# A change to a kernel

A Trainium2 kernel in Tile. Each change is traced through the code before it is run; then its result is given, and at the end why.

## The inputs

From the reference program:

~~~python
D_MODEL = 1024
BATCH = 1
SEQ = 1024
DEPTH = 2
DEC_BATCH = 1
DEC_SEQ = 256
PAST_LEN = 128
HEAD_DIM = 64
A_HEADS = 4
A_VDIM = 2 * HEAD_DIM
B_HEADS = 4
C_HEADS = 4
MEM_TOKENS = 256
GRID_W = 64
NA_ROWS = 8
NA_COLS = 16
T5_BUCKETS = 32
T5_MAX_DIST = 128
Q_BLOCK = 128
D_FF = 2816
CONV_WIDTH = 3
EPS = 1e-6
A_QK = A_HEADS * HEAD_DIM
A_V = A_HEADS * A_VDIM
B_W = B_HEADS * HEAD_DIM
C_W = C_HEADS * HEAD_DIM
MIX_WIDTH = A_V + B_W + C_W
IN_SPLITS = (A_QK, A_QK, A_QK, A_QK, A_V, B_W, B_W, B_W, C_W)
IN_WIDTH = 4 * A_QK + A_V + 3 * B_W + C_W
kernel_name = 'hymba_diff_natten_mem_encoder'
_drawn_inputs = setup_inputs
def setup_inputs(seed: int = 0) -> dict:
    key = jax.random.key(seed)
    ks = jax.random.split(key, 32)
    nrm = jax.random.normal
    f32 = jnp.float32
    def gain(k, shape):
        return 1.0 + 0.02 * nrm(k, shape, f32)
    return {
        'x_prompt': nrm(ks[0], (BATCH, SEQ, D_MODEL), f32),
        'x_sample': nrm(ks[1], (DEC_BATCH, DEC_SEQ, D_MODEL), f32),
        'mem_prompt': nrm(ks[2], (BATCH, MEM_TOKENS, D_MODEL), f32),
        'mem_sample': nrm(ks[3], (DEC_BATCH, MEM_TOKENS, D_MODEL), f32),
        'norm1_g': gain(ks[4], (DEPTH, D_MODEL)),
        'w_in': nrm(ks[5], (DEPTH, D_MODEL, IN_WIDTH), f32) * D_MODEL ** -0.5,
        'qn_a': gain(ks[6], (DEPTH, HEAD_DIM)),
        'kn_a': gain(ks[7], (DEPTH, HEAD_DIM)),
        'lam_q1': 0.1 * nrm(ks[8], (DEPTH, HEAD_DIM), f32),
        'lam_k1': 0.1 * nrm(ks[9], (DEPTH, HEAD_DIM), f32),
        'lam_q2': 0.1 * nrm(ks[10], (DEPTH, HEAD_DIM), f32),
        'lam_k2': 0.1 * nrm(ks[11], (DEPTH, HEAD_DIM), f32),
        'subln_g': gain(ks[12], (DEPTH, A_VDIM)),
        'rel_bias': 0.5 * nrm(ks[13], (T5_BUCKETS, A_HEADS), f32),
        'qn_b': gain(ks[14], (DEPTH, HEAD_DIM)),
        'kn_b': gain(ks[15], (DEPTH, HEAD_DIM)),
        'na_bias': 0.5 * nrm(ks[16], (DEPTH, B_HEADS, 2 * NA_ROWS - 1, 2 * NA_COLS - 1), f32),
        'mem_g': gain(ks[17], (DEPTH, D_MODEL)),
        'w_mem_kv': nrm(ks[18], (DEPTH, D_MODEL, 2 * C_W), f32) * D_MODEL ** -0.5,
        'qn_c': gain(ks[19], (DEPTH, HEAD_DIM)),
        'kn_c': gain(ks[20], (DEPTH, HEAD_DIM)),
        'w_out': nrm(ks[21], (DEPTH, MIX_WIDTH, D_MODEL), f32) * MIX_WIDTH ** -0.5,
        'norm2_g': gain(ks[22], (DEPTH, D_MODEL)),
        'w_up': nrm(ks[23], (DEPTH, D_MODEL, 2 * D_FF), f32) * D_MODEL ** -0.5,
        'conv_w': nrm(ks[24], (DEPTH, CONV_WIDTH, 2 * D_FF), f32) * CONV_WIDTH ** -0.5,
        'conv_b': 0.01 * nrm(ks[25], (DEPTH, 2 * D_FF), f32),
        'w_down': nrm(ks[26], (DEPTH, D_FF, D_MODEL), f32) * D_FF ** -0.5,
    }
def setup_inputs(seed=0):
    import zlib
    import numpy as np
    out = dict(_drawn_inputs(seed))
    spreads = {}
    factors = {'qn_a': 4.185,
     'kn_a': 4.14,
     'lam_q1': 2.99,
     'subln_g': 3.866,
     'qn_b': 8.0,
     'kn_b': 8.0,
     'mem_g': 8.0,
     'qn_c': 8.0,
     'kn_c': 8.0,
     'norm2_g': 3.002,
     'conv_b': 5.872}
    for name, (base, spread) in spreads.items():
        noise = np.random.default_rng([zlib.crc32(name.encode()), seed]).standard_normal(out[name].shape)
        drawn = base * np.exp(spread * noise) if base else spread * noise
        out[name] = __import__('jax').numpy.asarray(drawn.astype(out[name].dtype))
    for name, factor in factors.items():
        out[name] = (out[name] * factor).astype(out[name].dtype)
    return out
~~~

## The kernel

This version passes the check below. Parts that the changes do not touch are left out, as marked.

~~~python
import itertools
import math
from contextlib import ExitStack
import numpy as np
import concourse.bass as bass
import concourse.tile as tile
from concourse import mybir
from concourse._compat import with_exitstack
F32 = mybir.dt.float32
F32R = mybir.dt.float32r
I32 = mybir.dt.int32
AF = mybir.ActivationFunctionType
# ... lines 13 to 18 left out
KD = 8
# ... lines 20 to 29 left out
V_N1, V_N2, V_NM, V_QK, V_SUB, V_CONV = 0, 16, 32, 48, 60, 62
# ... lines 31 to 33 left out
CH = ((256, 4, 0, 0), (512, 2, 0, 2), (512, 2, 512, 6))
# ... lines 35 to 56 left out
):
# ... lines 58 to 63 left out
    pool = ctx.enter_context(tc.tile_pool(name="slots", bufs=NSLOT))
# ... lines 65 to 67 left out
    pp1 = ctx.enter_context(tc.tile_pool(name="pp1", bufs=4, space=PSUM))
    dram = ctx.enter_context(tc.tile_pool(name="scratch", bufs=1, space=DRAM))
    def slot(shape=(1024,), dt=F32, n="s"):
# ... lines 71 to 78 left out
        return pp1.tile([128, *shape], F32, tag="p1", name=nm(n))
# ... lines 80 to 176 left out
    def norm_sq(acc, t, i):
        s = slot(t.shape[1:], n="sq")
        act(out=flat(s), in_=flat(t), func=AF.Square)
        def half(x):
            a = x.shape[1] // 2
            dve.tensor_tensor(out=x[:, 0:a], in0=x[:, 0:a], in1=x[:, a:2 * a], op=OP.add)
            return x[:, 0:a]
        def add():
            x = s
            if t.shape[1] == 4 or i == 3:
                x = half(s)
            if not acc:
                acc.append(x)
            else:
                (pol if now else dve).tensor_tensor(out=acc[0], in0=acc[0], in1=x, op=OP.add)
                if t.shape[1] == 4 or i == 2:
                    acc[0] = half(acc[0])
        now = i == 1 and t.shape[1] == 2
        if now:
            add()
        return (lambda: None) if now else add
    def norm_a(xt):
        acc = []
        for i, t in enumerate(xt):
            norm_sq(acc, t, i)()
        return acc
    def norm_root(acc, T, r=None):
        nt = T // 128
        ps = P1(n="pn")
        x = acc[0][:, 0]
# ... lines 207 to 219 left out
    def norm_parts(xt, st, T, g0, hs, ls, every=4):
        rs = []
        def tile(i):
            def f():
                t = xt[i]
# ... lines 225 to 233 left out
                hs.append(h)
                ls.append(lo)
            return f
        return [lambda: rs.append(norm_spread(st(), T))] + [tile(i) for i in range(len(xt))]
    def norm_stat(acc, T, rs):
        nt = T // 128
        st = norm_root(acc, T, rs)
# ... lines 241 to 248 left out
    def gain_tile(t, i, g0, hs, ls, beside=False):
        a = t.shape[1]
        h, lo = slot(t.shape[1:], F32R, n="hh"), slot(t.shape[1:], F32R, n="hl")
        g = [vcol(g0 + a * i + j) for j in range(a)]
        if beside:
            y = slot(t.shape[1:], n="xg")
            for j in range(a):
                act(out=y[:, j], in_=t[:, j], func=AF.Copy, scale=g[j])
            copy(flat(h), flat(y))
            pol.tensor_tensor(out=flat(lo), in0=flat(y), in1=f32(flat(h)), op=OP.subtract)
        else:
            for j in range(a):
                act(out=h[:, j], in_=t[:, j], func=AF.Copy, scale=g[j])
            for j in range(a):
                dve.scalar_tensor_tensor(out=lo[:, j], in0=t[:, j], scalar=g[j], in1=f32(h[:, j]),
                                         op0=OP.mult, op1=OP.subtract)
        hs.append(h)
        ls.append(lo)
    def gain_split(xt, g0):
        hs, ls = [], []
        for i, t in enumerate(xt):
            gain_tile(t, i, g0, hs, ls)
# ... lines 271 to 325 left out
    def lambdas():
# ... lines 327 to 331 left out
        dve.tensor_reduce(out=e[:, 0:4], in_=pr.rearrange("p a b c -> p (a b) c"), op=OP.add, axis=AX.X)
# ... lines 333 to 377 left out
    def mem_norm(l):
# ... lines 379 to 383 left out
        def sq():
            d["acc"] = norm_a(d["mt"])
        def stat():
            d["spread"] = norm_stat(d["acc"], 512, rsx[:, l, 10:14])
# ... lines 388 to 390 left out
    def mem_products(l, due):
# ... lines 392 to 394 left out
        for i in range(2):
# ... lines 396 to 400 left out
            sq.append(qk_square(ps, 512))
# ... lines 402 to 434 left out
    def load_x(src, c):
        T, a, _, i0 = CH[c]
        ts = []
        for i in range(KD // a):
            t = slot((a, T), n="x")
            dma(out=flat(t), in_=src[i0 + i])
            ts.append(t)
# ... lines 442 to 445 left out
    def v_units(l, u, g, H, c):
# ... lines 447 to 450 left out
        def unit(tp):
            ps = []
            def f():
                ps.append(P1((2, 256), n="pv"))
                for t in range(2):
                    for k in range(KD):
                        wh, wl = g[k // 4]
                        t1 = 128 * (2 * tp + t)
                        ah, al = fk(H[0], c, k)[:, t1:t1 + 128], fk(H[1], c, k)[:, t1:t1 + 128]
# ... lines 460 to 462 left out
            def e():
                if not vt:
                    vt.append(slot((4, 256), n="vt"))
# ... lines 466 to 475 left out
    def v_begin(l, H):
        g = v_get(l, 2)
        units = v_units(l, 2, g, H, 0)
        units[0][0]()
        early[l] = (g, units)
    def projections(l, H, er, hook):
# ... lines 482 to 484 left out
        def due(at, f):
            later.append((at, next(count), f))
# ... lines 487 to 497 left out
        for c in range(3):
            for i, u in enumerate(us):
                if len(g) == i:
                    g.append(v_get(l, u))
                hook("v", 2 * c + i)
                units = v_units(l, u, g[i], H, c) if c or i or not begun else begun[1]
# ... lines 504 to 517 left out
        for i, (name, p, kind) in enumerate(COLS):
# ... lines 519 to 525 left out
            grp["z"].append(z)
            for c in (1, 0, 2):
                T, _, t0, _ = CH[c]
                ps = P1(n="pc")
                for k in range(KD):
                    mm3(ps[:, :T], wh[:, k], wl[:, k], fk(H[0], c, k), fk(H[1], c, k), k == 0, k == KD - 1)
# ... lines 532 to 571 left out
        for c in range(3):
            hook("v", 8 + c)
            for k, (f, e) in enumerate(v_units(l, 1, g, H, c)):
# ... lines 575 to 592 left out
    def pipe(steps, filler):
        ticks = {}
        for t, st in enumerate(steps):
            for place, lag, f in st:
                ticks.setdefault(t + lag, []).append((place, t, f))
# ... lines 598 to 609 left out
    def softmax4(st, src, p):
        dve.tensor_reduce(out=st[:, 0:4], in_=src, op=OP.min, axis=AX.X)
        for i in range(4):
            expo(p[:, i], src[:, i], st[:, i:i + 1], st[:, 4 + i:5 + i])
    def panel_step(qk, bias, v_ap, osb):
        d = {}
        def s0():
# ... lines 617 to 628 left out
            dve.tensor_reduce(out=st[:, 0:4], in_=src, op=OP.min, axis=AX.X)
# ... lines 630 to 652 left out
    def c_steps(l, osb, S):
# ... lines 654 to 687 left out
        for p in range(2):
# ... lines 689 to 691 left out
            for qb in range(0, 8, 2):
# ... lines 693 to 695 left out
                st.append(panel_step(qk, None, v_ap(0), lambda p=p, qb=qb: osb[6 + p][0][:, qb:qb + 2, :]))
# ... lines 697 to 699 left out
            st.append(panel_step(qk, None, v_ap(1), lambda p=p: osb[6 + p][1]))
            out.append((prep(p), st))
        return out
    def b_step(i, p, osb, S):
# ... lines 704 to 711 left out
        def s0():
# ... lines 713 to 715 left out
            for hd in range(2):
# ... lines 717 to 728 left out
                d["p"].append(s)
# ... lines 730 to 733 left out
        def s1():
            d["at"] = []
            for hd in range(2):
# ... lines 737 to 746 left out
                d["at"].append(at)
            if nkt == 5:
                for hd in range(2):
                    dve.tensor_copy(d["at"][hd][0:64, 4], p5[0:64, hd])
# ... lines 751 to 762 left out
    def b_steps(l, osb, S):
        def prep(p):
            r = {}
            cp = dve.tensor_copy if p else copy
            def load(hd, i):
                def f():
# ... lines 769 to 778 left out
                    if i == 0:
# ... lines 780 to 784 left out
                        S["bt", p].append((bt, bi))
# ... lines 786 to 788 left out
            def split(hd, i):
                def f():
                    t = r.pop((hd, i))
                    if i == 0:
# ... lines 793 to 795 left out
                        S["bs", p].append(sp)
# ... lines 797 to 803 left out
        for p in range(2):
# ... lines 805 to 812 left out
            out.append((prep(p), st))
        return out
    def a_step(l, h, qb, osb, S):
# ... lines 816 to 818 left out
        def half(c):
            st = d["st"]
            H = S["a", h]
            q, (kh, kl) = H["q"][c], H["k"][c]
# ... lines 823 to 826 left out
            d["p"].append(p)
            m, bl = st[:, c:c + 1], st[:, 2 + c:3 + c]
            ml, mr = st[:, 4 + c:5 + c], st[:, 6 + c:7 + c]
            if hi < 1024:
                dve.tensor_reduce(out=mr, in_=ps[:, hi:], op=OP.min, axis=AX.X)
            if lo:
                dve.tensor_reduce(out=ml, in_=ps[:, :lo], op=OP.min, axis=AX.X)
# ... lines 834 to 872 left out
    def a_sample(l, h, osb, S):
        d = {}
        def s0():
            st = stats()
            H = S["a", h]
            sp, kl, tb = H["sp"], H["skl"], S["tb"][h // 2][:, h % 2]
# ... lines 879 to 916 left out
    def a_prep(l, h, osb, S):
        p, r0 = h // 2, 64 * (h % 2)
        H = S["a", h] = {"q": [None, None], "k": [None, None]}
        r = {}
        cp = copy if h else dve.tensor_copy
        def load_s():
# ... lines 923 to 935 left out
            H["vs"] = vs
        def split_s():
# ... lines 938 to 942 left out
            H.update(sp=sp, skl=kl)
        def load(n):
            def f():
                if n == "q1":
                    H["va"] = slot((8, 128), n="va")
                    dma(out=H["va"], in_=vd[l][p][2:10, :, 128 * (h % 2):128 * (h % 2) + 128].rearrange("t p n -> p t n"))
# ... lines 949 to 951 left out
        def split(n):
            def f():
# ... lines 954 to 956 left out
                H[n[0]][int(n[1]) - 1] = x[0] if n[0] == "q" else x
# ... lines 958 to 995 left out
    def out_pieces(l, stage, MIX, X, src):
# ... lines 997 to 999 left out
        def piece(gi, c, m0, nm_):
            T, a, _, i0 = CH[c]
            def f():
# ... lines 1003 to 1012 left out
                if X[c][m // a] is None:
                    X[c][m // a] = slot((a, T), n="x")
                    dma(out=flat(X[c][m // a]), in_=src[i0 + m // a])
                x = X[c][m // a][:, m % a:m % a + nm_]
# ... lines 1017 to 1024 left out
                if stage < 2 and (m + nm_) % a == 0:
                    xt, i = X[c][m // a], i0 + m // a
                    X[c][m // a] = None
                    stores.append(lambda: dma(out=xd[i], in_=flat(xt)))
# ... lines 1029 to 1031 left out
        for gi in range(n):
            for c in range(3):
                for m0 in range(0, nmc, 2 if c == 0 else 1):
                    pieces.append((gi, c, piece(gi, c, m0, 2 if c == 0 else 1)))
        return pieces
    def ff_up(H, w):
        wh, wl = w_view(w, 8)
        z = {}
        def piece(c, k0, k1):
            def f():
# ... lines 1042 to 1049 left out
                for k in range(k0, k1):
                    mm3(o, wh[:, k], wl[:, k], fk(H[0], c, k), fk(H[1], c, k), k == 0, k == KD - 1)
# ... lines 1052 to 1056 left out
    def ff_conv(l, t, z, a, s):
        w0, w1, w2, b = [vcol(V_CONV + (l * 44 + t) * 4 + i) for i in range(4)]
        out = []
        for acc, c, n in ((a, 1, 1024), (s, 0, 256)):
            def src(c=c):
                return z[0][:, :256] if c == 0 else flat(z[1])
            def f(acc=acc, n=n, src=src):
                act(out=acc, in_=src(), func=AF.Identity, scale=w1, bias=b)
                dve.scalar_tensor_tensor(out=acc[:, 1:n], in0=src()[:, 0:n - 1], scalar=w0, in1=acc[:, 1:n],
                                         op0=OP.mult, op1=OP.add)
            def g(acc=acc, n=n, src=src):
                dve.scalar_tensor_tensor(out=acc[:, 0:n - 1], in0=src()[:, 1:n], scalar=w2, in1=acc[:, 0:n - 1],
# ... lines 1069 to 1071 left out
    def ff_act(av, sv, ag, sg, au, silu=False):
        out = []
        for a, g, n in ((av, ag, 1024), (sv, sg, 256)):
# ... lines 1075 to 1082 left out
            out.append(f)
# ... lines 1084 to 1104 left out
    def ff_down(X, *parts):
        out = []
        for c in range(3):
            T, a, t0, _ = CH[c]
            def step(c, m0, n, T=T, a=a, t0=t0):
                def f():
# ... lines 1111 to 1117 left out
                    x = X[c][m0 // a][:, m0 % a:m0 % a + n]
# ... lines 1119 to 1123 left out
    def layer(l, H, er, hook, tail):
        S = {"tb": [None, None]}
# ... lines 1126 to 1143 left out
        projections(l, H, er, hk)
        mark(nc, f"att{l}")
        MIX = [[[None] * (KD // CH[c][1]) for c in range(3)] for _ in range(2)]
        X = [[None] * (KD // CH[c][1]) for c in range(3)]
# ... lines 1148 to 1150 left out
        for h in range(4):
            steps.append(a_sample(l, h, osb, S))
            steps += [a_step(l, h, qb, osb, S) for qb in range(8)]
        at = {}
        def on(t, f):
            at.setdefault(t, []).append(f)
# ... lines 1157 to 1171 left out
        add(t_a + 3, lambda: [(2600, f) for _, _, f in out_pieces(l, 0, MIX, X, xin if l == 0 else xd)])
# ... lines 1173 to 1186 left out
        add(ta[2] + 6, lambda: [(1300, f) for _, _, f in out_pieces(l, 1, MIX, X, xd)])
        last = {}
        def drop():
# ... lines 1190 to 1194 left out
            last["p"] = out_pieces(l, 2, MIX, X, xd)
# ... lines 1196 to 1219 left out
        def nb(c):
            H2[0][c], H2[1][c] = [], []
            return norm_parts(X[c], lambda: st[c], CH[c][0], V_N2 + 8 * l, H2[0][c], H2[1][c], 4)
# ... lines 1223 to 1225 left out
        for c in (1, 2):
            for i in range(len(X[c])):
                X[c][i] = slot((CH[c][1], CH[c][0]), n="x")
                dma(out=flat(X[c][i]), in_=xd[CH[c][3] + i])
# ... lines 1230 to 1233 left out
        at = {5: fin[:1], 6: fin[1:], 10: [lambda: nr(1)], 13: n1[:2], 14: n1[2:3],
              15: [lambda: w_ahead(2, 1)] + n1[3:4], 17: n1[4:]}
        i = 0
        adds = []
        for c in (1, 2, 0):
            mine = [f for _, cc, f in pcs if cc == c]
            st[c] = []
            per = len(mine) // len(X[c])
            for k, f in enumerate(mine):
# ... lines 1243 to 1245 left out
                if k % per == per - 1:
                    adds.append(norm_sq(st[c], X[c][k // per], k // per))
# ... lines 1248 to 1258 left out
        for j in range(NFF):
# ... lines 1260 to 1273 left out
            else:
# ... lines 1275 to 1280 left out
                dn = ff_down(X, (wd, au_prev))
# ... lines 1282 to 1299 left out
        dn = ff_down(X, (wd, au_prev))[:12]
        pv, zv = ff_up(H2, w_get(l, t0, 1, 1))
        au = {}
        cv, ac = ff_conv(l, j, zv, av, sv), ff_act(av, sv, ag, sg, au, True)
        for i, f in enumerate(pv[8:] + pv[:8]):
            f()
            if i == 1:
                pend += cv[2:] + ac[1:]
            flush(1)
            if i > 1 and len(dn) > 6:
                dn.pop(0)()
        pend += ff_end(l, j, zv, av, ag, au)
        wd2 = w_get(l, G_FF + 3 * (NFF - 1) + 2, 4, 1)
        late = ff_down(X, (wd2, au))[:12] + ff_down(X, (wd, au_prev), (wd2, au))[12:]
        while len(pend) > 4:
            flush(1)
        for i, f in enumerate(late[:4]):
            flush(1)
            f()
            tail(X, 0, i)
            if dn:
                dn.pop(0)()
        for f in dn:
            f()
        for i, f in enumerate(late[4:]):
            f()
            tail(X, 1 + i // 8, i % 8)
    with tc.manual_schedule():
        dma(out=vc, in_=vec)
        X = [[]]
        for k in range(2):
            t = slot((4, 256), n="x")
            dma(out=flat(t), in_=xin[k])
            X[0].append(t)
            w_load()
        prologue()
        to_sel = constants()
        w_ahead(0, 4)
        X += [load_x(xin, c) for c in (1, 2)]
        state = {}
        def fresh():
            state["H"] = [[[] for _ in range(3)] for _ in range(2)]
            state["er"], state["spread"] = slot(n="er"), {}
            state["acc"] = [[] for _ in range(3)]
        def stat1(c, l):
            T, _, t0, _ = CH[c]
            b0 = (0, 2, 6)[c]
            state["spread"][c] = norm_stat(state["acc"][c], T, rsx[:, l, b0:b0 + T // 128])
        def rows(c):
            state["spread"].pop(c)(state["er"], ROW[c])
        def tables(what, i, l):
            if what == "v":
                if i == 0:
                    state["mem"] = mem_norm(l)
                if i in (0, 3, 4, 5):
                    state["mem"][(0, 3, 4, 5).index(i)]()
                if i == 3 or i == 5:
                    w_ahead(i // 2, 1)
            if what == "stat":
                stat1(i, l)
            if what == "col" and i == 0:
                na_rows(l)
            if what == "col" and 6 <= i < 10:
                na_load(l, i - 6)
            if what == "col" and 8 <= i < 12:
                na_mask(l, i - 8)
            if what == "col" and i in (1, 2, 3):
                rows(i - 1)
        def hook0(what, i):
            if what == "v" and i < 3:
                c = i
                if c:
                    for k, t in enumerate(X[c]):
                        gain_tile(t, k, V_N1, state["H"][0][c], state["H"][1][c])
                state["acc"][c] = norm_a(X[c])
            if (what, i) == ("col", 3):
                lambdas()
                t5_load()
            if (what, i) == ("col", 5):
                t5_table()
            tables(what, i, 0)
# ... lines 1381 to 1386 stand in the diff
                        dma(out=yout[CH[c][3] + i // 2], in_=flat(X[c][i // 2]))
                    return
                if (c, i) == (0, 0):
                    fresh()
                while late:
                    late.pop(0)()
# ... lines 1393 to 1400 stand in the diff
                        v_begin(l + 1, state["H"])
            return tail
        def hook1(what, i):
            tables(what, i, 1)
        fresh()
        for l in range(L):
            if l == 0:
                for k, t in enumerate(X[0]):
                    gain_tile(t, k, V_N1, state["H"][0][0], state["H"][1][0])
                    w_split(dve)
                to_sel()
            layer(l, state["H"], state["er"], (hook0, hook1)[l], make_tail(l))
def _layout(inputs):
    a = {k: np.asarray(v) for k, v in inputs.items()}
    f = np.float32
    def feat(xp, xs):
        out = np.empty((10, 128, 1024), f)
        xs = xs.T.reshape(2, 4, 128, 256).transpose(0, 2, 1, 3)
        out[0:2] = xs.reshape(2, 128, 1024)
        for c in range(2):
            xc = xp[512 * c:512 * c + 512].T.reshape(4, 2, 128, 512).transpose(0, 2, 1, 3)
            out[2 + 4 * c:6 + 4 * c] = xc.reshape(4, 128, 1024)
        return out
    xin = feat(a["x_prompt"][0], a["x_sample"][0])
    mem = np.concatenate([a["mem_prompt"][0], a["mem_sample"][0]], 0)
    memin = mem.T.reshape(4, 2, 128, 512).transpose(0, 2, 1, 3).reshape(4, 128, 1024)
    def col(w, c):
        return w[:, c:c + 128].reshape(8, 128, 128).transpose(1, 0, 2).reshape(128, 1024)
    def vunit(w, c):
        return w[:, c:c + 256].reshape(2, 4, 128, 256).transpose(0, 2, 1, 3).reshape(2, 128, 1024)
    gran = np.empty((L, NG, 128, 1024), f)
    for l in range(L):
        wi = a["w_in"][l]
        for u, c in enumerate((1024, 1280, 2048)):
            gran[l, 2 * u:2 * u + 2] = vunit(wi, c)
        base = {"q1": 0, "q2": 256, "k1": 512, "k2": 768, "qb": 1536, "kb": 1792, "qc": 2304}
        for i, (name, p, _) in enumerate(COLS):
            gran[l, G_COL + i] = col(wi, base[name] + 128 * p)
        wo = a["w_out"][l].reshape(8, 128, 8, 128)
        for g0, n, nmc, ks in OUT_ST:
            for g in range(n):
                w = wo[list(ks)][:, :, g * nmc:g * nmc + nmc]
                gran[l, G_OUT + g0 + g] = w.transpose(1, 2, 0, 3).reshape(128, 1024)
        for j in range(NFF):
            gran[l, G_FF + 3 * j] = col(a["w_up"][l], 128 * j)
            gran[l, G_FF + 3 * j + 1] = col(a["w_up"][l], 2816 + 128 * j)
            gran[l, G_FF + 3 * j + 2] = a["w_down"][l][128 * j:128 * j + 128]
        gran[l, G_MEM] = col(a["w_mem_kv"][l], 0)
        gran[l, G_MEM + 1] = col(a["w_mem_kv"][l], 128)
        gran[l, G_MEM + 2:G_MEM + 4] = vunit(a["w_mem_kv"][l], 256)
    vec = np.zeros((128, VEC_W), f)
    for l in range(L):
        vec[:, V_N1 + 8 * l:V_N1 + 8 * l + 8] = a["norm1_g"][l].reshape(8, 128).T
        vec[:, V_N2 + 8 * l:V_N2 + 8 * l + 8] = a["norm2_g"][l].reshape(8, 128).T
        vec[:, V_NM + 8 * l:V_NM + 8 * l + 8] = a["mem_g"][l].reshape(8, 128).T
        for i, n in enumerate(("qn_a", "kn_a", "qn_b", "kn_b", "qn_c", "kn_c")):
            vec[:, V_QK + 6 * l + i] = np.tile(a[n][l], 2)
        vec[:, V_SUB + l] = a["subln_g"][l]
        for t in range(44):
            o = V_CONV + (l * 44 + t) * 4
            vec[:, o:o + 3] = a["conv_w"][l][:, 128 * t:128 * t + 128].T
            vec[:, o + 3] = a["conv_b"][l][128 * t:128 * t + 128]
    lamv = np.stack([a["lam_q1"], a["lam_q2"], a["lam_k1"], a["lam_k2"]])
    cst = np.zeros((128, CST_W), f)
    cst[:, C_ID:C_ID + 128] = np.eye(128)
    cst[:, C_ONE:C_ONE + 128] = 1.0
    cols = np.arange(64)
    lo = np.clip(cols - 8, 0, 48)
    win = (cols[None, :] >= lo[:, None]) & (cols[None, :] < lo[:, None] + 16)
    cst[:, C_MASK:C_MASK + 64] = np.tile(np.where(win, 0.0, BIG), (2, 1))
    for i in range(4):
        for hd in range(2):
            cst[64 * hd:64 * hd + 64, C_SUM + 70 + hd] = 1.0
            for r in (0, 32, 64, 96):
                cst[r + 2 * i + hd, C_BC + 128 * i + 64 * hd:C_BC + 128 * i + 64 * hd + 64] = 1.0
    onehot = np.zeros((32, 512), f)
    for n in range(512):
        rp = n - 255
        m = abs(rp)
        b = m if m < 8 else 7 + sum(m >= t for t in (8, 12, 16, 23, 32, 46, 64, 91))
# ... lines 1481 to 1485 left out
def kernel(**inputs):
# ... lines 1487 to 1493 left out
    for name in _INS:
        x = np.ascontiguousarray(laid[name])
        arrays[f"in_{name}_dram"] = x
        args.append(nc.dram_tensor(f"in_{name}_dram", x.shape, _mybir.dt.from_np(x.dtype), kind="ExternalInput").ap())
    args.append(nc.dram_tensor("out_0_dram", (10, 128, 1024), F32, kind="ExternalOutput").ap())
# ... lines 1499 to 1506 left out
~~~

## The check

Each version is built for the chip and then run in the instruction-level simulator with its race detector on. The run must end, and the outputs must be finite and agree with the reference within bounds. A version can fail by a data race, a semaphore race, a deadlock, NaN or inf, wrong values, a read of memory that it has not written, or a refusal by the build. The simulator fills memory that was never written with NaN and refuses most reads of bytes that still belong to an earlier tile. Tile gives a tile its slot at its first write; tiles of one tag take their slots in the order in which the code first writes them, while other ready work may be reordered; a deadlock over slots is found when the kernel is built. The race detector takes semaphore waits and drains, with what follows from them, as order. Queue order serves between TensorE's matmuls and transposes, except in the row-tile case below; on another engine it does not order a compute instruction's write after an earlier compute instruction's read, whatever the distance. It also counts as data races, when nothing orders them, two engines on one PSUM bank and 32-partition quadrant, reads included; two matmuls from different row tiles of one tiling mode into one bank and quadrant; and two Pool instructions in which different Q7 cores both read or both write the same 16 partitions, the cores being counted from each operand's start partition. A wait on an engine's compute instruction covers its earlier compute instructions. Most reads of SBUF or PSUM bytes last written under another tensor's name are refused, padding included.

## Change 1, to the kernel above

~~~diff
--- before.py
+++ after.py
@@ -1381,6 +1381,9 @@
         def make_tail(l):
             last = l == L - 1
             late = []
+            def begin(c, k):
+                gain_tile(X[c][k], k, V_N1 + 8 * (l + 1), state["H"][0][c], state["H"][1][c], c > 0)
+                late.append(norm_sq(state["acc"][c], X[c][k], k))
             def tail(X, c, i):
                 if last:
                     if i % 2 == 1:
@@ -1393,8 +1396,7 @@
                 if i % 2 == 1:
                     k = i // 2
                     dma(out=xd[CH[c][3] + k], in_=flat(X[c][k]))
-                    gain_tile(X[c][k], k, V_N1 + 8 * (l + 1), state["H"][0][c], state["H"][1][c], c > 0)
-                    late.append(norm_sq(state["acc"][c], X[c][k], k))
+                    begin(c, k)
                     if (c, i) == (2, 7):
                         late.pop()()
                     if (c, i) == (1, 7):
~~~

### Trace

1. Hunk one adds `begin(c, k)` inside `make_tail`: it calls `gain_tile` on `X[c][k]`, writing tiles of the `slots` pool into `state["H"]`, and appends `norm_sq(state["acc"][c], X[c][k], k)` to `late`. Hunk two replaces those two calls in `tail` by `begin(c, k)`. No PSUM bank, semaphore or DRAM index is named anew.

2. Names first. `c`, `k` are parameters of `begin`; `l`, `late` and `state` are closures with the same objects as before. `late` is still popped by `late.pop(0)()` and `late.pop()()`, so order and count stay. That part is neutral.

3. Which `X` does `begin` read? The old lines stood in `def tail(X, c, i)`, whose parameter is the list passed by `tail(X, 0, i)` in `layer`, the second-half result. `begin` has no such parameter and stands beside `tail`, not in it. Its `X` resolves to the enclosing function's, set by `X = [[]]`, `X[0].append(t)` and `X += [load_x(xin, c) for c in (1, 2)]`. `layer` binds its own local `X`. So `begin` reads the tiles loaded from `xin` at the start, while `dma(out=xd[...], in_=flat(X[c][k]))` one line above still uses the parameter.

4. Do indices and shapes hold? Trips, only for l = 0 since `last` returns for l = 1: first (0,1) gives k = 0, tile (4, 256); middle (1,3) gives k = 1, tile (2, 512); last (2,7) gives k = 3. The outer lists have 2, 4 and 4 tiles of these shapes. No index error, and ScalarE, VectorE and GpSimd operands are legal SBUF ones as before. The fault is not a Python or operand refusal.

5. What would the numbers be if the reads went through? Layer 1's `H` and `acc` would come from the layer input rather than from layer 0's output, while the residual in `xd` is right. Finite, and far from the reference. Whether the program gets that far depends on storage.

6. Lifetime of the outer tiles. Before the change their last reads are the `gain_tile` and `norm_a(X[c])` calls of `hook0` and the ones for `X[0]` before `layer(0)`; `out_pieces(l, 0, MIX, X, xin if l == 0 else xd)` loads the input again from DRAM, so nothing else uses them. After it, their last accessors are the end of layer 0. A tile is released after all its accessors, so 2 + 4 + 4 = 10 slots stay occupied through attention, output products and the whole feed-forward part.

7. Is there room for 10 more? `NSLOT` is on a left-out line, so the exact total cannot be formed. A ceiling can: a default slot is 1024 fp32 = 4 KiB, and the Trainium skill's SBUF page gives about 208 KiB usable per partition on trn2, hence at most 52 slots with nothing else in SBUF.

8. Demand in the feed-forward loop. The layer's `X` holds 10 tiles, live from their loads to `tail`. `H2` high and low hold 20, read by `ff_up` up to the last j. With the outer ten, 40 of 52 are pinned, leaving 12 even before constants, `vc` and other pools. In that loop there also live: the up-projection granule's high and low (2), those of the two down granules `wd` and `wd2` around the end (4), `av`, `ag` (2), `au_prev` and `au` products and prefetched weights. Their sizes are partly unprinted, but 8 plus these reaches or passes 12.

9. The code's own shape agrees: `X[c][m // a] = None` with `stores.append` spills residual tiles between output stages, and they are loaded again. Such spilling suggests slots are scarce rather than ten being spare.

10. What does a shortage do? A new tile's first write needs a slot; the slots wanted belong to outer tiles whose release needs `gain_tile` and `norm_sq` of `tail`, which stand behind that write and need the feed-forward result. The wait closes on itself: a slot cycle, found at build. Could the slot instead be handed over and a stale tile read? Release follows the late accessors, so hand-over early is not expected.

11. Weighing: the wrong `X` is certain. Met first is the build, where ten extra pinned slots most likely make a deadlock. Should `NSLOT` allow for them, wrong values would follow at layer 1. The forecast is a deadlock over slots.

Verdict before the run: it deadlocks (chance of passing: 2 in 100).

### Result

The version deadlocked.

~~~text
DeadlockException: Deadlock detected!
Tile pq418_3122 (needed by I-3123, InstMatmult from kernel.py::313) is waiting for a slot of tag 'p1' of pool 'pp1' (bufs=4); all of that tag's slots are held by pq416_3108, pq417_3111, pv399_2958, pv414_3056.
Tile hr398_2955 (needed by I-2956, InstDMACopy from kernel.py::582) is waiting for a slot of tag 's' of pool 'slots' (bufs=48); all of that tag's slots are held by bt395_2948, bt396_2949, er16_179, hh40_301, hh42_307, hh44_313, hh46_319, hh54_391, hh56_397, hh58_403, hh60_409, hl41_302, hl43_308, hl45_314, hl47_320, hl55_392, hl57_398, hl59_404, hl61_410, hr394_2943, hr397_2952, qo378_2849, vb392_2939, wh368_2805, wh370_2809, wh389_2934, wl369_2806, wl371_2810, wl390_2935, wr373_2815, x10_167, x11_169, x12_171, x13_173, x14_175, x15_177, x1_140, x3_144, x8_163, x9_165, z280_2166, z300_2306, z3 [cut]
If the tiles on a line above must be live at the same time, raise bufs= for their tag or give some of them another tag.
  line 1501, in kernel: with _tile.TileContext(nc) as tc:
~~~

## Trying a fix

Steps 3, 6 and 10 found this fault. The message bears them out at the first layer's projections: with `bufs=48`, x1_140, x3_144, x8_163 through x15_177 are the ten tiles of the outer `X`, still holding `slots` while hr398_2955 waits. The line cut off ends the holder list. `begin(c, k)` lacks the list that `tail` receives. A repair must hand it over.

~~~diff
--- before.py
+++ after.py
@@ -1382,5 +1382,5 @@
             last = l == L - 1
             late = []
-            def begin(c, k):
+            def begin(X, c, k):
                 gain_tile(X[c][k], k, V_N1 + 8 * (l + 1), state["H"][0][c], state["H"][1][c], c > 0)
                 late.append(norm_sq(state["acc"][c], X[c][k], k))
@@ -1397,5 +1397,5 @@
                     k = i // 2
                     dma(out=xd[CH[c][3] + k], in_=flat(X[c][k]))
-                    begin(c, k)
+                    begin(X, c, k)
                     if (c, i) == (2, 7):
                         late.pop()()
~~~

With `X` a parameter, `begin` works on the list that `tail(X, 0, i)` and `tail(X, 1 + i // 8, i % 8)` pass, so the ten outer tiles end with `hook0` and `norm_a` again and their slots come free. The calls, their order and the closures `l`, `late` and `state` equal those of the passing version, so no slot, PSUM tile or instruction is added. Only a mistake in matching the patched lines remains as a risk. Chance of passing: 98 in 100.

The patched version passed the check.

The run confirms that binding `X` to `tail`'s list cures the fault: `begin` stays, no order is added, and nothing of the change is given up. It does not test a chip, on which the patched version was not run. No other place to mend shows. The words "at the first layer's projections" rest partly on a guess: `kernel.py::582` falls in the left-out lines 575 to 592.

## Why change 1 failed

The rule that decides: a slot is reused only after its tile's last accessor, and a free name in a nested function is looked up where the function is written, not where it is called. Before the change, the two calls stood inside `def tail(X, c, i)`, whose parameter hid the outer list. The input tiles were then last read before `layer` and in the "v" hooks, by `gain_tile` and `norm_a(X[c])`, so their slots came back early.

On a chip. The build stops while the instructions are being ordered, so no program exists and nothing reaches a chip.

The trace in hindsight. The forecast of a deadlock was right, and steps 3 and 6 decided it. Step 10 is false in one clause: the late `gain_tile` and `norm_sq` read the outer input tiles, so they do not need the feed-forward result, as step 5 implies. They wait because the tiles that they write come later in the order of first writes, and the cycle still closes.

Steps 7 to 9 rested on a left-out `NSLOT`: the ceiling of 52 (208 / 4 KiB) is sound, and the message gives 48, which leaves 38 beside the outer ten. Step 8 recounts correctly to 10 + 10 + 20 = 40, but looked for the shortage in the feed-forward loop. The message shows it earlier, at a tile requested while `bt` and `qo` tiles are live. Step 9's spilling argument was a guess; the result settles that slots were too scarce for ten more.

Step 5's wrong values were never reached, because the build stopped first. The patched version cannot produce them, since its `begin` works on the list that `tail` receives.

To carry over. When lines move out of a function into a sibling helper, check which binding each free name now has; a name captured from the outer scope can give old tiles a late accessor and hold their slots through all the code between.
